# A change to a kernel

A Trainium2 kernel in raw Bass. Each change is traced through the code before it is run; then its result is given, and at the end why.

## The inputs

From the reference program:

~~~python
D_MODEL = 1024
BATCH = 1
SEQ = 512
DEPTH = 1
D_RNN = D_MODEL
N_LRU_BLOCKS = 16
LRU_BLOCK = D_RNN // N_LRU_BLOCKS
CONV_WIDTH = 4
LRU_C = 8.0
N_HEADS = 16
HEAD_DIM = 64
N_KV_GROUPS = 4
HEADS_PER_GROUP = N_HEADS // N_KV_GROUPS
D_ATTN = N_HEADS * HEAD_DIM
D_KV = N_KV_GROUPS * HEAD_DIM
CMP_LEN = 32
CMP_STRIDE = 16
CMP_HIDDEN = 256
SEL_LEN = 64
SEL_TOPK = 16
WINDOW = 512
Q_BLOCK = 64
FORCE_SCORE = 1e4
R_SEL = SEL_LEN // CMP_STRIDE
R_CMP = CMP_LEN // CMP_STRIDE
ALIBI_MAX_BIAS = 8.0
D_FF = 2816
D_PLE = 256
NORM_EPS = 1e-6
_IN_SIZES = (D_RNN, D_RNN, D_ATTN, D_KV, D_KV, D_KV, D_KV, D_KV, D_KV, 3 * N_HEADS, D_MODEL, D_MODEL)
D_IN = sum(_IN_SIZES)
IN_SPLITS = tuple(int(c) for c in np.cumsum(_IN_SIZES)[:-1])
DEPTH_2 = 2
CTX_LEN = 256
GRID_W = 64
N_HEADS_2 = 8
N_KV_HEADS = 2
GQA = N_HEADS_2 // N_KV_HEADS
ATTN_WIDTH = N_HEADS_2 * HEAD_DIM
KV_WIDTH = N_KV_HEADS * HEAD_DIM
WINDOW_2 = 128
ATTN_BLOCK = 128
ATTN_SCALE = HEAD_DIM ** -0.5
CHUNK = 128
def setup_inputs(seed=0):
    out = dict(first_inputs(seed))
    for name, value in second_inputs(seed + 1).items():
        if name != "x":
            out[name + "_2"] = value
    return out
def setup_inputs(seed=0):
    import zlib
    import numpy as np
    out = dict(_drawn_inputs(seed))
    spreads = {}
    factors = {'lru_ba': 7.438,
     'lru_bx': 5.674,
     'cmp_pos_k': 26.358,
     'cmp_pos_v': 3.229,
     'ple_b_gate': 23.205,
     'attn_sink_2': 46.497,
     'gm_bs_2': 23.555,
     'b_rg_2': 5.25,
     'b_re_2': 15.719,
     'ctx_2': 3.009}
    for name, (base, spread) in spreads.items():
        noise = np.random.default_rng([zlib.crc32(name.encode()), seed]).standard_normal(out[name].shape)
        drawn = base * np.exp(spread * noise) if base else spread * noise
        out[name] = jnp.asarray(drawn.astype(out[name].dtype))
    for name, factor in factors.items():
        out[name] = (out[name] * factor).astype(out[name].dtype)
    return out
~~~

## The kernel

This version passes the check below. Parts that the changes do not touch are left out, as marked.

~~~python
from contextlib import ExitStack, contextmanager
import itertools
import numpy as np
import concourse.bass as bass
from concourse import mybir
P = 128
F32 = mybir.dt.float32
U32 = mybir.dt.uint32
ALU = mybir.AluOpType
ACT = mybir.ActivationFunctionType
AX = mybir.AxisListType.X
D = 1024
KT = D // P
S = 512
ST = S // P
NHEAD, HD, NGRP = 16, 64, 4
# ... lines 17 to 29 left out
C = 256
T = S + C
TT = T // P
# ... lines 33 to 43 left out
        self.sem, self.base = sem, 0
    def wait(self, eng, n):
        eng.wait_ge(self.sem, n + self.base)
    def passed(self, n):
        self.base += n
class Ring:
    SLOTS, EARLY_SLOTS = 6, 4
    EARLY = 19
    WORDS = 4096
    def __init__(self, nc, ctx, chunks):
        self.buf = ctx.enter_context(nc.sbuf_tensor("weight_ring", [P, self.SLOTS, self.WORDS], F32))
        self.landed = [ctx.enter_context(nc.semaphore(f"weights_landed{s}")) for s in range(self.SLOTS)]
        self.chunks, self.loads, self.uses = chunks, 0, 0
# ... lines 57 to 68 left out
    def view(self, n, words=None):
        return self.buf[:, self.slot(n), 0:words or self.WORDS]
    def feed(self, sp, upto):
        while self.loads < min(upto, len(self.chunks)):
            n, src = self.loads, self.chunks[self.loads]
            words = int(np.prod(src.shape[1:]))
            dst = self.view(n, words)
            if len(src.shape) == 3:
                dst = dst.rearrange("p (a b) -> p a b", a=src.shape[1])
# ... lines 78 to 81 left out
    def take(self, eng, words=None, n=None):
        if n is None:
            n = self.uses
            self.uses += 1
        eng.wait_ge(self.landed[self.slot(n)], 16 * self.turn(n))
        return self.view(n, words)
    def used(self, sem, value, n=None):
        self.last_use[self.uses - 1 if n is None else n] = (sem, value)
# ... lines 90 to 94 left out
        def _(sp):
            for s in signals:
                sp.sem_inc(s.sem, 1)
# ... lines 98 to 108 left out
            def _(dve):
                c.nc.vector.memset(c.mean_w[:, :], 1.0 / D)
                if c.stat_count == 1:
                    c.nc.vector.memset(c.ones[:, :], 1.0)
                    c.nc.vector.memset(c.eps[:, :], EPS)
        yield
def project(nc, out, weights, rhs, tiles=KT):
    for k in range(tiles):
        last = nc.tensor.matmul(out, weights[:, k * P:(k + 1) * P], rhs(k), start=(k == 0), stop=(k == tiles - 1))
    return last
HALF, KH = S // 2, KT // 2
def half(h):
    return slice(h * HALF, (h + 1) * HALF)
FIRST, SIXTH, SEVENTH, FIFTH, WHOLE, FOURTH, THIRD = range(1, 8)
class Pairs:
    def __init__(self, c):
        sem = lambda n: Signal(c.sem(f"pair_{n}"))
# ... lines 126 to 149 stand in the diff
    v.tensor_tensor(f.T2, B22, f.T1, ALU.subtract)
    dve.drain()
    v.tensor_tensor(f.T4, f.T2, B21, ALU.subtract).then_inc(f.token_sums.sem, 1)
def weight_sums(c, pool, p, top, bottom):
    f, g = c.pairs, c.nc.gpsimd
    A11, A12, A21, A22 = top[:, 0:KH * P], top[:, KH * P:], bottom[:, 0:KH * P], bottom[:, KH * P:]
    if p >= 2:
        f.product.wait(pool, 7 * (p - 1))
    g.tensor_tensor(f.S1(p), A21, A22, ALU.add).then_inc(f.weight_sums.sem, 1)
    pool.drain()
    g.tensor_tensor(f.S2(p), f.S1(p), A11, ALU.subtract).then_inc(f.weight_sums.sem, 1)
    g.tensor_tensor(A21, A11, A21, ALU.subtract).then_inc(f.weight_sums.sem, 1)
    pool.drain()
# ... lines 163 to 178 stand in the diff
    if p >= 1:
        f.crossed.wait(pe, p)
# ... lines 181 to 186 stand in the diff
    product(f.bank5, f.S4(p), B22, starts=False)
def read_first(c, act, p, scale=1.0):
    f = c.pairs
    f.product.wait(act, 7 * p + FIRST)
# ... lines 191 to 215 stand in the diff
    squared, rooted, var_ready = c.ph[0], c.ph[2], c.sig("ln_var_ready")
    npiece = S // NORM_WIDTH
    cols = lambda i: slice(i * NORM_WIDTH, (i + 1) * NORM_WIDTH)
    with ExitStack() as ctx:
        SQ = ctx.enter_context(nc.sbuf_tensor("x_squared", [P, KT, S], F32))
        with nc.Block(no_gpsimd_drain=True) as block:
            @block.sync
            def _(sp):
# ... lines 224 to 226 left out
                for dst, src in c.const_loads:
                    sp.dma_start(dst, src).then_inc(c.consts_landed, 16)
# ... lines 229 to 232 left out
            def _(act):
# ... lines 234 to 237 left out
                for i in range(npiece):
                    var_ready.wait(act, i + 1)
# ... lines 240 to 242 left out
            def _(pe):
                for i in range(npiece):
                    squared.wait(pe, i + 1)
                    for k in range(KT):
                        last = nc.tensor.matmul(ps[:, i, 0:NORM_WIDTH], c.mean_w[:, :], SQ[:, k, cols(i)],
                                                start=(k == 0), stop=(k == KT - 1))
                    last.then_inc(var_ready.sem, 1)
# ... lines 250 to 262 left out
def recurrent_mixer(c):
    nc, H, Y, ps, ring = c.nc, c.H, c.Y, c.ps, c.ring
    with ExitStack() as ctx:
        def sb(name, shape):
            return ctx.enter_context(nc.sbuf_tensor(name, shape, F32))
        sem = c.sem
# ... lines 269 to 285 left out
        z_read = sem("rnn_z_read")
# ... lines 287 to 290 left out
        at = {step: p for p, step in enumerate(order)}
        after = {j: order[at["gate", j] + 1] for j in range(KT)}
# ... lines 293 to 312 left out
        with nc.Block(no_gpsimd_drain=True) as block:
            @block.gpsimd
            def _(pool):
                nc.gpsimd.memset(WG[:], 0.0).then_inc(zeroed, 1)
                for p, step in enumerate(order):
                    (n, t), (m, u) = halves(*step)
                    weight_sums(c, pool, p, wide(n)(ring.take(pool, n=n))[t], wide(m)(ring.take(pool, n=m))[u])
            @block.tensor
            def _(pe):
                for n in range(KT + 1):
                    ring.uses += 1
                def pair(step):
# ... lines 325 to 331 stand in the diff
                    if kind == "gate":
                        ring.used(f.product.sem, 7 * (at[step] + 1), n=j)
                        if j == 0:
                            pe.wait_ge(gates_w, 64)
# ... lines 336 to 341 left out
                f.whole_read.wait(pe, len(order) - 1)
# ... lines 343 to 346 left out
            def _(act):
                def copy_whole(step):
                    kind, j = step
                    f.product.wait(act, 7 * at[step] + WHOLE)
                    if kind == "conv" and j >= 2:
                        act.wait_ge(xc_ready, j - 1)
                    nc.scalar.copy(outputs(*step)[0][:, half(0)], f.bank1(at[step])).then_inc(f.whole_read.sem, 1)
# ... lines 354 to 358 left out
                nc.scalar.copy(XR[:, 0, CONV - 1:], ps[:, 7, :]).then_inc(z_read, 1)
# ... lines 360 to 388 left out
            def _(dve):
# ... lines 390 to 405 left out
                def inner(step):
                    to = outputs(*step)
# ... lines 408 to 410 left out
                def outer(step):
                    to = outputs(*step)
# ... lines 413 to 455 left out
            def _(sp):
                sp.wait_ge(zeroed, 1)
                for g, w in enumerate((c.ios["lru_wa"], c.ios["lru_wx"])):
                    for h in range(2):
                        sp.dma_start(WG[64 * h:64 * h + 64, g, :, 64 * h:64 * h + 64],
                                     w.rearrange("(t h) d e -> h d t e", h=2)[h]).then_inc(gates_w, 16)
                ring.feed(sp, ring.uses + Ring.EARLY_SLOTS)
# ... lines 463 to 468 left out
    nc, H, ps, ring, Q, KK = c.nc, c.H, c.ps, c.ring, c.Q, c.KK
    with ExitStack() as ctx:
        def sb(name, shape):
            return ctx.enter_context(nc.sbuf_tensor(name, shape, F32))
# ... lines 473 to 480 left out
        z_ready, z_read = c.att_z_ready, c.sem("att_z_read")
# ... lines 482 to 614 left out
    nc, ps, Q, H, ring = c.nc, c.ps, c.Q, c.H, c.ring
# ... lines 616 to 625 left out
            def _(sp):
                sp.dma_start(PC[:, :, :], c.ios["cmp_bias"]).then_inc(bias_in, 16)
                sp.dma_start(MASK[:, :, :], c.ios["cmp_mask"]).then_inc(mask_in, 16)
                for h in range(3):
                    sp.dma_start(c.bias[:, h, :], c.ios["causal_bias"][h]).then_inc(c.bias_in[h], 16)
# ... lines 631 to 703 left out
def done(r, tiles):
    return r == tiles
# ... lines 706 to 708 left out
    nc, ps, Q, KK = c.nc, c.ps, c.Q, c.KK
    with ExitStack() as ctx:
        def sb(name, shape):
            return ctx.enter_context(nc.sbuf_tensor(name, shape, F32))
        BIAS, bias_in, ring = c.bias, c.bias_in, c.ring
# ... lines 714 to 716 left out
        by_tile = o_read, = [c.sig("attn_o_read")]
# ... lines 718 to 732 left out
            def _(sp):
                ring.feed(sp, c.early_chunk + Ring.SLOTS)
                for h in range(3, NHEAD):
                    m_ready.wait(sp, ((h - 3) // 2 * UNITS + UNITS - 1) * 4 + (2 if (h - 3) % 2 == 0 else 4))
                    sp.dma_start(BIAS[:, h % 3, :], c.ios["causal_bias"][h]).then_inc(bias_in[h % 3], 16)
# ... lines 738 to 861 left out
        last = c.nc.tensor.matmul(out, c.mean_w[:, :], squares[:, k], start=(k == 0), stop=(k == KT - 1))
# ... lines 863 to 868 left out
        last = v.scalar_tensor_tensor(out=out[:, k], in0=src[:, k, half(h)], scalar=c.vec(gain, k),
                                      in1=c.rstd[:, half(h)], op0=ALU.mult, op1=ALU.mult)
# ... lines 871 to 876 left out
    nc, ps, ring, H, X, Y, Q = c.nc, c.ps, c.ring, c.H, c.X, c.Y, c.Q
# ... lines 878 to 881 left out
        z_ready, z_read, y_ready = (c.sig(f"project_{n}").sem for n in ("z_ready", "z_read", "added"))
        squared, rooted, finished, var_ready = c.ph[0], c.ph[2], c.ph[3], c.sig("ln_var_ready")
# ... lines 884 to 983 left out
            def _(sp):
                ring.feed(sp, ring.uses + Ring.SLOTS)
# ... lines 986 to 999 left out
    nc, ps, ring, H = c.nc, c.ps, c.ring, c.H
# ... lines 1001 to 1004 left out
        U3 = ctx.enter_context(nc.sbuf_tensor("ffn_sum3", [P, HALF], F32))
        z_ready, silu_ready, a_ready = c.sem("ffn_z_ready"), c.sem("ffn_silu_ready"), c.sem("ffn_hidden_ready")
        o_ready = c.sem("ffn_out_ready")
        cond_in, cond_silu, ada_used = c.sem("conditions_landed"), c.sem("conditions_silu"), c.sem("ada_chunks_used")
        token_sums, weight_sums, first_copied = c.pairs.token_sums, c.pairs.weight_sums, c.pairs.first_read
        diagonal, crossed = c.pairs.diagonal, c.pairs.crossed
        token_sums.passed(1)
        zeros_in = c.x_in
        squared, rooted, finished, var_ready = c.ph[0], c.ph[2], c.ph[3], c.sig("ln_var_ready")
# ... lines 1014 to 1018 left out
        at = {which: ring.uses + n for n, which in enumerate(order)}
        PLAIN = 2
        B11, B12, B21, B22 = H[:, 0:KH, half(0)], H[:, 0:KH, half(1)], H[:, KH:KT, half(0)], H[:, KH:KT, half(1)]
        scratch = out.rearrange("p k t -> p (k t)")
        T1, T2, T4 = (scratch[:, n * KH * HALF:(n + 1) * KH * HALF].rearrange("p (k t) -> p k t", k=KH) for n in range(3))
        T3 = B12
        tail = scratch[:, 3 * KH * HALF:]
        U2 = lambda p: tail[:, (p % 2) * HALF:(p % 2 + 1) * HALF]
        UP = tail[:, 2 * HALF:4 * HALF]
        slot = lambda n: c.X[:, 2 * n:2 * n + 2, S:T]
        S1, S2, S4 = (lambda p: slot(2 * p % 3)), (lambda p: slot(3)), (lambda p: slot((2 * p + 1) % 3))
        in_slot = lambda s: lambda k: s[:, k // 2, (k % 2) * P:(k % 2 + 1) * P]
        in_chunk = lambda w: lambda k: w[:, k * P:(k + 1) * P]
        COPIED, SIX, WHOLE, SEVEN, FIVE, FOUR, LAST = range(1, 8)
# ... lines 1033 to 1266 left out
def per_layer_embedding(c):
    nc, ps, ring, X = c.nc, c.ps, c.ring, c.X
    with ExitStack() as ctx:
        PT_ = ctx.enter_context(nc.sbuf_tensor("ple_p", [P, 2, S], F32))
        SG = ctx.enter_context(nc.sbuf_tensor("ple_gate", [P, KT, S], F32))
        p_in, z_ready, s_ready, t_ready, added = (c.spare.pop() for _ in range(5))
# ... lines 1273 to 1292 left out
            def _(act):
                for j in range(KT):
                    z_ready.wait(act, j + 1)
                    nc.scalar.activation(SG[:, j, :], ps[:, j % 4, :], ACT.Sigmoid, bias=c.vec("ple_b", j))\
                        .then_inc(s_ready.sem, 1)
# ... lines 1298 to 1307 left out
            def _(sp):
                sp.dma_start(PT_[:, :, :], c.ios["pT"].rearrange("(k p) t -> p k t", p=P)).then_inc(p_in.sem, 16)
                sp.dma_start(X[:, :, S:T], c.ios["ctxT"].rearrange("(k p) t -> p k t", p=P)).then_inc(c.x_in, 16)
                ring.feed(sp, ring.uses + Ring.SLOTS)
                sp.wait_ge(c.x_in, 32)
# ... lines 1313 to 1316 left out
NPIECE = 384
H2_ORDER = [h for t in range(4) for h in (t, 4 + t)]
U_AT = {0: 1, S: S + 2}
UW = T + 3
# ... lines 1321 to 1327 left out
        self.tiles = self.cols // P
# ... lines 1329 to 1336 left out
SLOTS = max(u.most * u.cap for u in UNITS)
# ... lines 1338 to 1345 left out
NK = KAT["half"].stop
# ... lines 1347 to 1350 left out
    for a, b, i, at, mask in ((0, 1, 1, 128, 0), (1, 0, 1, 128, 0), (0, 1, 2, 256, 384), (1, 0, 2, 256, 384)))
def window_steps(with_context):
# ... lines 1353 to 1355 left out
    for k, (segs, prods) in enumerate(WIN_STEPS):
        a, at = segs[0][0], 768 if k < 2 else 0
        i = ST + k // 2
        out.append((segs[:1] + [(a, i, at, 256, 384)] + segs[1:], prods + [(a, i, at, S, C)]))
    return out
def second_chunks(ios):
    out = []
    for l in range(NL):
# ... lines 1364 to 1370 stand in the diff
    return out
def expert_chunks(ios, l, e):
    at = slice(l * NEXP + e, l * NEXP + e + 1) if isinstance(e, int) else bass.ds(e + l * NEXP, 1)
    up = [ios[n][at].rearrange("e (h p c) n -> p (e h) (c n)", h=2, c=4) for n in ("w1", "w3")]
    return up + [ios["w2"][at].rearrange("e (g p c) n -> p (e g) (c n)", g=2, c=2)]
def second_setup(c):
    c.signals = {}
    c.spare = []
# ... lines 1379 to 1390 left out
        def _(dve):
            for k in range(KT):
                for v, (at, width) in enumerate(parts):
                    nc.vector.tensor_scalar(HX[:, k, at:at + width], c.X[:, k, at:at + width],
                                            c.mod[:, l, 8 * (n + 1) + k, v:v + 1], c.mod[:, l, 8 * n + k, v:v + 1],
                                            ALU.mult, ALU.add)
def mixer_inputs(c, l, HX, MIX, K, VG, parts):
    nc, ps, ring = c.nc, c.ps, c.ring
    last_layer = l == NL - 1
    whole = [(0, S)] if last_layer else [(0, NPIECE), (NPIECE, NPIECE)]
    ntok = (S if last_layer else T) // P
    with ExitStack() as ctx:
        def sb(name, shape):
            return ctx.enter_context(nc.sbuf_tensor(f"{name}_{l}", shape, F32))
        UP, CX = sb("conv_in", [P, 2, UW]), sb("conv_cx", [P, 2, T])
        COS, SIN, ROT = sb("rope_cos", [P, S]), sb("rope_sin", [P, S]), sb("rope_rot", [P, P])
        WS, BS, CW = sb("gm_w", [P, 4, P]), sb("gm_b", [P, 2, P]), sb("conv2_w", [P, 2, 3])
        BN, MV, RV = sb("gm_bn", [P, TT, 6]), sb("gm_mean_var", [P, TT, 2]), sb("gm_rstd", [P, TT, 2])
        consts, z_ready, z_read = c.sig("stage_transfers_landed"), c.sig("mix2_z_ready"), c.sig("mix2_z_read")
        nat_ready, nat_read = c.sig("mix2_nat_ready"), c.sig("mix2_nat_read")
# ... lines 1411 to 1438 stand in the diff
                    n = NPIECE if i < ntok else P
                    for k in range(KT):
# ... lines 1441 to 1482 stand in the diff
                    sp.dma_start(dst, c.ios[src]).then_inc(consts.sem, 16)
                sp.dma_start(WS[:, :, :], c.ios["gm_w"][l]).then_inc(consts.sem, 16)
                sp.dma_start(BS[:, :, :], c.ios["gm_b"][l]).then_inc(consts.sem, 16)
                sp.dma_start(CW[:, :, :], c.ios["conv2"][l]).then_inc(consts.sem, 16)
                ring.feed(sp, ring.uses + Ring.SLOTS)
            @block.scalar
            def _(act):
                for i in range(TT):
                    nat_ready.wait(act, i + 1)
                    last = nc.scalar.copy(VG[:, i, 0:P], ps[:, 4 + i % 2, 0:P])
# ... lines 1493 to 1515 stand in the diff
                nat_read.wait(dve, TT)
                for i in range(ntok):
                    v.bn_stats(BN[:, i, :], VG[:, i, P:])
                dve.drain()
                for i in range(ntok):
                    v.bn_aggr(MV[:, i, :], BN[:, i, :])
                dve.drain()
# ... lines 1523 to 1583 stand in the diff
    width = T if l < NL - 1 else S
    with ExitStack() as ctx:
        def sb(name, shape):
            return ctx.enter_context(nc.sbuf_tensor(f"{name}_{l}", shape, F32))
        MASK, SINK, LEAST = sb("win_mask", [P, 1024]), sb("win_sink", [P, H2]), sb("win_minus_sink", [P, H2])
        PR, PT = sb("win_probs", [P, 2, 1408]), sb("win_turned", [P, 2, 1408])
        NM, RS, ES, SC = (sb(f"win_{n}", [P, 2, 4]) for n in ("negmax", "sum", "sink_exp", "scale"))
        SUNK = sb("win_step_sinks", [P, 4, len(plan), len(plan[0][0])])
        consts, sunk = c.sig("win_consts_landed"), c.sig("attn_pool_done")
# ... lines 1593 to 1612 left out
        with nc.Block(no_gpsimd_drain=True) as block:
            @block.sync
            def _(sp):
                sp.dma_start(MASK[:, :], c.ios["win_mask"]).then_inc(consts.sem, 16)
                sp.dma_start(SINK[:, :], c.ios["sink"][l]).then_inc(consts.sem, 16)
# ... lines 1618 to 1731 left out
    nc, ps, ring = c.nc, c.ps, c.ring
    with ExitStack() as ctx:
        Z = ctx.enter_context(nc.sbuf_tensor(f"mix2_out_{l}", [P, 4, S], F32))
        z_ready, z_read, added = c.sig("project_z_ready"), c.sig("project_z_read"), c.sig("project_added")
        pieces = [(k, v, at, n) for k in range(KT) for v, (at, n) in enumerate(parts)]
# ... lines 1737 to 1762 left out
            def _(dve):
                for u, (tile, v, at, n) in enumerate(pieces):
                    z_read.wait(dve, u + 1)
                    x = c.X[:, tile, at:at + n]
                    nc.vector.scalar_tensor_tensor(out=x, in0=x, scalar=ALPHA, in1=Z[:, u % 4, 0:n],
                                                   op0=ALU.mult, op1=ALU.add).then_inc(added.sem, 1)
            @block.sync
            def _(sp):
                ring.feed(sp, ring.uses + Ring.SLOTS)
# ... lines 1772 to 1774 left out
    nc, ps, X = c.nc, c.ps, c.X
# ... lines 1776 to 1779 left out
    squared, var_ready = c.sig("ln_squared"), c.sig("ln_var_ready")
# ... lines 1781 to 1789 left out
        def sb(name, shape):
            c.stat_count = c.stat_count + 1
            return ctx.enter_context(nc.sbuf_tensor(f"{name}{c.stat_count}", shape, F32))
        VAR = sb("ln_var", [P, 2, T])
        HX, l, which = modulated
# ... lines 1795 to 1797 left out
        scale_of = lambda k, i: c.mod[:, l, 8 * (which + 1) + k, group(i):group(i) + 1]
# ... lines 1799 to 1906 left out
        def sb(name, shape):
            return ctx.enter_context(c.nc.sbuf_tensor(f"{name}_{l}", shape, F32))
# ... lines 1909 to 1913 left out
        self.consts = c.sig("route_consts_landed")
# ... lines 1915 to 1917 left out
        for dst, src in ((self.WR[:, :, :], ios["w_router"][self.l].rearrange("(k p) n -> p k n", p=P)),
                         (self.BR[:, :], ios["b_router"][self.l]), (self.TRI[:, :], ios["earlier"]),
                         (self.K32[:, :], ios["router_consts"][self.l]), (self.IDS[:, :], ios["token_ids"][self.l])):
            sp.dma_start(dst, src).then_inc(self.consts.sem, 16)
def route(c, l, router, R, nt):
    nc, ps, units_of = c.nc, c.ps, UNITS[l]
    cap, nblk, steps = units_of.cap, units_of.most, units_of.steps
    with ExitStack() as ctx:
        def sb(name, shape, dt=F32):
            return ctx.enter_context(nc.sbuf_tensor(f"{name}_{l}", shape, dt))
# ... lines 1928 to 1949 left out
            def _(sp):
                for b in range(3):
                    router.stored[b].wait(sp, 16 * len(range(b, nt, 3)))
# ... lines 1953 to 1987 left out
            def _(act):
                to_exp.wait(act, 1)
                nc.scalar.activation(GE[:, 0:nt, :], GE[:, 0:nt, :], ACT.Exp)
                nc.scalar.activation(V1[:, 3, 0, 0:nt], V1[:, 2, 0, 0:nt], ACT.Exp).then_inc(exped.sem, 1)
# ... lines 1992 to 2080 left out
                v.scalar_tensor_tensor(out=single, in0=units, scalar=1.0, in1=const("inner"), op0=ALU.is_le, op1=ALU.mult)
# ... lines 2082 to 2086 left out
                v.tensor_tensor(several, const("inner"), single, ALU.subtract)
# ... lines 2088 to 2185 left out
                v.tensor_scalar(R.index[:, 0:nblk], ps[:, 5, 0:nblk], const("half"), None, ALU.add).then_inc(placed.sem, 1)
# ... lines 2187 to 2210 left out
        def sb(name, shape, dt, ctx=ctx):
            return ctx.enter_context(c.nc.sbuf_tensor(f"{name}_{l}", shape, dt))
        self.slot, self.gate = sb("slots", [P, 2, TT], U32), sb("expert_gates", [P, 2, TT], F32)
# ... lines 2214 to 2219 left out
    nc, ps, ring = c.nc, c.ps, c.ring
    units = UNITS[l]
    cap, groups, cols, tiles = units.cap, units.groups, units.cols, units.tiles
    quarters, hidden_rows = groups == 4, slice(0, 2 * units.cap)
    with ExitStack() as ctx:
        def sb(name, shape, dt=F32):
            return ctx.enter_context(nc.sbuf_tensor(f"{name}_{l}", shape, dt))
# ... lines 2227 to 2424 left out
                def place(parts):
                    at = slice(parts[0] * Ring.WORDS // 4, (parts[-1] + 1) * Ring.WORDS // 4)
                    last = v.tensor_copy(THIRD[:, 0, at], THIRD[:, 3, at])
                    if parts[-1] == 3:
                        last.then_inc(third_copied.sem, 1)
# ... lines 2430 to 2491 left out
    nc, ps, X = c.nc, c.ps, c.X
# ... lines 2493 to 2498 left out
    turned, added = c.sig("combine_turned"), c.sig("combine_added")
    mean_ready, centred = c.sig("ln_mean_ready"), c.sig("ln_centred")
    squared, var_ready = c.sig("ln_squared"), c.sig("ln_var_ready")
    rooted, scaled, shifted = c.ph[1], c.ph[2], c.ph[3]
    with ExitStack() as ctx:
        def sb(name, shape):
            c.stat_count = c.stat_count + 1
            return ctx.enter_context(nc.sbuf_tensor(f"{name}{c.stat_count}", shape, F32))
# ... lines 2507 to 2514 left out
        scale_of = lambda k, i: c.mod[:, to, 8 * (which + 1) + k, group(i):group(i) + 1]
# ... lines 2516 to 2651 left out
        def _(dve):
            nc.vector.memset(c.mean_w[:, :], 1.0 / D)
    def sb(name, shape, l, stack):
        return stack.enter_context(nc.sbuf_tensor(f"{name}_{l}", shape, F32))
    def mixer_buffers(l):
        outer, inner = ExitStack(), ExitStack()
# ... lines 2658 to 2662 left out
        parts = both if l < NL - 1 else seq
# ... lines 2664 to 2694 left out
def second_arrays(np_, a, arrays, tiles):
# ... lines 2696 to 2717 left out
    consts = np_.zeros((NL, P, NK), np_.float32)
# ... lines 2719 to 2754 left out
    def tiles(name, at, n):
        return ios[name][at:at + n].rearrange("t p w -> p t w")
# ... lines 2757 to 2768 left out
def build_program(nc, ios):
    with ExitStack() as ctx:
        c = Core()
        c.nc, c.ios = nc, ios
        def sb(name, shape, dt=F32):
            return ctx.enter_context(nc.sbuf_tensor(name, shape, dt))
        def sem(name):
            return ctx.enter_context(nc.semaphore(name))
        c.sem = sem
        c.sb = sb
        c.ring = Ring(nc, ctx, chunk_list(ios))
        c.ps = ctx.enter_context(nc.psum_tensor("psum", [P, 8, 512], F32))
# ... lines 2781 to 2786 left out
        c.att_z_ready, c.gm_ready = sem("att_z_ready"), sem("attn_gates_projected")
        c.w2_landed, c.out_read, c.x_in = sem("cmp_w2_landed"), sem("ffn_out_read"), sem("context_landed")
        c.ph = [Signal(sem(f"{name}")) for name in
                ("stage_squares_or_tiles", "stage_partial_sums", "stage_means", "stage_inverse")]
        c.const_loads = [(c.ident[:, :], ios["ident"]), (c.vecs[:, :, :], ios["vecs"])]
# ... lines 2792 to 2797 stand in the diff
            c.H = fsb("normed", [P, KT, S])
            with ExitStack() as mixers:
                c.Y = fsb("mixed", [P, KT, S], mixers)
                with stat_buffers(c):
# ... lines 2802 to 2826 left out
    def tiles(w):
        k, f = w.shape
        return _np.ascontiguousarray(w.reshape(k // P, P, f // P, P).transpose(2, 1, 0, 3)).reshape(f // P, P, k)
# ... lines 2830 to 2893 left out
~~~

## The check

Each version is built for the chip and then run in the instruction-level simulator with its race detector on. The run must end, and the outputs must be finite and agree with the reference within bounds. A version can fail by a data race, a semaphore race, a deadlock, NaN or inf, wrong values, a read of memory that it has not written, or a refusal by the build. The simulator fills memory that was never written with NaN and refuses most reads of bytes that still belong to an earlier tile. The race detector takes semaphore waits and drains, with what follows from them, as order. Queue order serves between TensorE's matmuls and transposes, except in the row-tile case below; on another engine it does not order a compute instruction's write after an earlier compute instruction's read, whatever the distance. It also counts as data races, when nothing orders them, two engines on one PSUM bank and 32-partition quadrant, reads included; two matmuls from different row tiles of one tiling mode into one bank and quadrant; and two Pool instructions in which different Q7 cores both read or both write the same 16 partitions, the cores being counted from each operand's start partition. A wait on an engine's compute instruction covers its earlier compute instructions. Most reads of SBUF or PSUM bytes last written under another tensor's name are refused, padding included.

## Change 1, to the kernel above

~~~diff
--- before.py
+++ after.py
@@ -126,24 +126,32 @@
         self.product, self.token_sums, self.weight_sums = sem("products"), sem("token_sums"), sem("weight_sums")
         self.first_read, self.whole_read = sem("first_read"), sem("whole_read")
         self.diagonal, self.crossed = sem("diagonal"), sem("crossed")
-        spare, ps = c.ring.buf[:, Ring.EARLY_SLOTS:, :], c.ps
-        sums = spare[:, 1, :].rearrange("p (n k t) -> p n k t", n=4, k=KH)
-        self.T1, self.T2, self.T3, self.T4 = (sums[:, n] for n in range(4))
-        piece = lambda at, n: spare[:, 0, at:at + n]
-        self.S1, self.S2, self.S4 = (lambda p, n=n: piece((3 * (p % 2) + n) * KH * P, KH * P) for n in range(3))
-        self.U2 = lambda p: piece(6 * KH * P + (p % 2) * HALF, HALF)
-        self.U3 = piece(6 * KH * P + 2 * HALF, HALF)
-        self.bank6, self.bank7, self.bank5, self.bank4 = (ps[:, n, 0:HALF] for n in range(4))
-        self.bank1 = lambda p: ps[:, 4 + p % 2, 0:HALF]
+    def place(self, c, width, first_banks, banks, sums, weights, outer, inner):
+        self.width, self.depth = width, len(first_banks)
+        self.tight = banks[0] == banks[3]
+        self.bank1 = lambda p: c.ps[:, first_banks[p % len(first_banks)], 0:width]
+        self.bank6, self.bank7, self.bank5, self.bank4 = (c.ps[:, n, 0:width] for n in banks)
+        self.T1, self.T2, self.T3, self.T4 = sums
+        self.S1, self.S2, self.S4 = (lambda p, n=n: weights[(3 * p + n) % len(weights)] for n in range(3))
+        self.U2, self.U3 = (lambda p: outer[p % 2]), inner
+    def half(self, h):
+        return slice(h * self.width, (h + 1) * self.width)
+    def quarters(self, x):
+        h0, h1 = self.half(0), self.half(1)
+        return x[:, 0:KH, h0], x[:, 0:KH, h1], x[:, KH:KT, h0], x[:, KH:KT, h1]
     def passed(self, n):
         for x, each in ((self.product, 7), (self.weight_sums, 4), (self.first_read, 1), (self.whole_read, 1),
                         (self.diagonal, 1), (self.crossed, 1)):
             x.passed(each * n)
-def quarters(x):
-    return x[:, 0:KH, half(0)], x[:, 0:KH, half(1)], x[:, KH:KT, half(0)], x[:, KH:KT, half(1)]
+def early_pairs(c):
+    spare, each = c.ring.buf[:, Ring.EARLY_SLOTS:, :], KH * P
+    sums = spare[:, 1, :].rearrange("p (n k t) -> p n k t", n=4, k=KH)
+    piece = lambda at, n: spare[:, 0, at:at + n]
+    c.pairs.place(c, HALF, (4, 5), (0, 1, 2, 3), [sums[:, n] for n in range(4)], [piece(n * each, each) for n in range(6)],
+                  [piece(6 * each + n * HALF, HALF) for n in range(2)], piece(6 * each + 2 * HALF, HALF))
 def token_sums(c, dve, x):
     f, v = c.pairs, c.nc.vector
-    B11, B12, B21, B22 = quarters(x)
+    B11, B12, B21, B22 = f.quarters(x)
     v.tensor_tensor(f.T1, B12, B11, ALU.subtract)
     v.tensor_tensor(f.T3, B22, B12, ALU.subtract)
     dve.drain()
@@ -163,16 +171,20 @@
     g.tensor_tensor(f.S4(p), A12, f.S2(p), ALU.subtract).then_inc(f.weight_sums.sem, 1)
 def pair_products(c, pe, p, top, bottom, x):
     f = c.pairs
-    B11, B12, B21, B22 = quarters(x)
+    B11, B12, B21, B22 = f.quarters(x)
     def product(to, weights, rhs, starts=True, stops=True):
         for k in range(KH):
             last = c.nc.tensor.matmul(to, weights[:, k * P:(k + 1) * P], rhs[:, k], start=(starts and k == 0),
                                       stop=(stops and k == KH - 1), skip_group_check=not (starts and stops))
         last.then_inc(f.product.sem, 1)
-    if p >= 2:
-        f.whole_read.wait(pe, p - 1)
+    if p >= f.depth:
+        f.whole_read.wait(pe, p - f.depth + 1)
     product(f.bank1(p), top[:, 0:KH * P], B11, stops=False)
+    if p == 0:
+        f.token_sums.wait(pe, 1)
     f.weight_sums.wait(pe, 4 * p + 2)
+    if p >= 1 and f.tight:
+        f.crossed.wait(pe, p)
     product(f.bank6, f.S2(p), f.T2)
     f.weight_sums.wait(pe, 4 * p + 3)
     product(f.bank7, bottom[:, 0:KH * P], f.T3)
@@ -181,6 +193,8 @@
     product(f.bank5, f.S1(p), f.T1, stops=False)
     f.first_read.wait(pe, p + 1)
     product(f.bank1(p), top[:, KH * P:], B21, starts=False)
+    if f.tight:
+        f.diagonal.wait(pe, p + 1)
     product(f.bank4, bottom[:, KH * P:], f.T4)
     f.diagonal.wait(pe, p + 1)
     f.weight_sums.wait(pe, 4 * p + 4)
@@ -191,25 +205,28 @@
     if p >= 2:
         f.crossed.wait(act, p - 1)
     c.nc.scalar.mul(f.U2(p), f.bank1(p), scale).then_inc(f.first_read.sem, 1)
+def sum_to(c, to, bank, scale, added):
+    for dst, a, b in (to if isinstance(to, list) else [(to, 0, c.pairs.width)]):
+        last = c.nc.vector.scalar_tensor_tensor(out=dst, in0=bank[:, a:b], scalar=scale, in1=added[:, a:b],
+                                                op0=ALU.mult, op1=ALU.add)
+    return last
 def inner_sums(c, dve, p, to22, scale=1.0):
-    f, v = c.pairs, c.nc.vector
+    f = c.pairs
     f.first_read.wait(dve, p + 1)
     f.product.wait(dve, 7 * p + SIXTH)
-    v.scalar_tensor_tensor(out=f.U2(p), in0=f.bank6, scalar=scale, in1=f.U2(p), op0=ALU.mult, op1=ALU.add)
+    sum_to(c, f.U2(p), f.bank6, scale, f.U2(p))
     dve.drain()
     f.product.wait(dve, 7 * p + SEVENTH)
-    v.scalar_tensor_tensor(out=f.U3, in0=f.bank7, scalar=scale, in1=f.U2(p), op0=ALU.mult, op1=ALU.add)
+    sum_to(c, f.U3, f.bank7, scale, f.U2(p))
     dve.drain()
     f.product.wait(dve, 7 * p + FIFTH)
-    v.scalar_tensor_tensor(out=to22, in0=f.bank5, scalar=scale, in1=f.U3, op0=ALU.mult, op1=ALU.add)\
-        .then_inc(f.diagonal.sem, 1)
+    sum_to(c, to22, f.bank5, scale, f.U3).then_inc(f.diagonal.sem, 1)
 def outer_sums(c, dve, p, to21, to12, scale=1.0):
-    f, v = c.pairs, c.nc.vector
+    f = c.pairs
     f.product.wait(dve, 7 * p + FOURTH)
-    v.scalar_tensor_tensor(out=to21, in0=f.bank4, scalar=-scale, in1=f.U3, op0=ALU.mult, op1=ALU.add)
+    sum_to(c, to21, f.bank4, -scale, f.U3)
     f.product.wait(dve, 7 * p + THIRD)
-    v.scalar_tensor_tensor(out=to12, in0=f.bank5, scalar=scale, in1=f.U2(p), op0=ALU.mult, op1=ALU.add)\
-        .then_inc(f.crossed.sem, 1)
+    sum_to(c, to12, f.bank5, scale, f.U2(p)).then_inc(f.crossed.sem, 1)
 NORM_WIDTH = 256
 def norm_and_start(c, ios):
     nc, ps, X, H = c.nc, c.ps, c.X, c.H
@@ -325,7 +342,6 @@
                     (n, t), (m, u) = halves(*step)
                     pair_products(c, pe, at[step], wide(n)(ring.take(pe, n=n))[t], wide(m)(ring.take(pe, n=m))[u], H)
                 project(nc, ps[:, 7, :], wide(0)(ring.take(pe, n=0))[0], lambda k: H[:, k, :]).then_inc(c.att_z_ready, 1)
-                f.token_sums.wait(pe, 1)
                 for step in order:
                     kind, j = step
                     pair(step)
@@ -1364,7 +1380,7 @@
         def tiles(name, at, n, per):
             return ios[name][per * l + at:per * l + at + n].rearrange("t p w -> p t w")
         out += [ios["w_nat2"][l].rearrange("(k p) n -> p k n", p=P)]
-        out += [tiles("w_in2", 0, 4, 13), tiles("w_in2", 4, 4, 13), tiles("w_in2", 8, 4, 13), tiles("w_in2", 12, 1, 13)]
+        out += [tiles("w_in2", 12, 1, 13), tiles("w_in2", 8, 4, 13), tiles("w_in2", 0, 4, 13), tiles("w_in2", 4, 4, 13)]
         out += [tiles("w_out2", 0, 4, KT), tiles("w_out2", 4, 4, KT)]
         for e in FIXED:
             out += expert_chunks(ios, l, e)
@@ -1411,28 +1427,52 @@
         rot_ready, rot_read = c.sig("mix2_rot_ready"), c.sig("mix2_rot_read")
         var_ready, root_ready = c.sig("mix2_var_ready"), c.sig("mix2_root_ready")
         v_ready, gm_ready = c.sig("mix2_v_ready"), c.sig("mix2_gm_ready")
-        def place(tile, at, n):
+        width = (S if last_layer else T) // 2
+        keys = whole + [(S, C)] if last_layer else whole
+        PAIRS = (8, 10, 0, 2, 4, 6)
+        f, each, nrot = c.pairs, KH * width, 5
+        at_nat, at_keys, at_in = ring.uses, ring.uses + 1, ring.uses + 2
+        slots, cursor = (ring.view(at_nat), ring.view(at_keys)), [0, 0]
+        def piece(r, n):
+            cursor[r] += n
+            assert cursor[r] <= Ring.WORDS
+            return slots[r][:, cursor[r] - n:cursor[r]]
+        by_tile = lambda x: x.rearrange("p (k t) -> p k t", k=KH)
+        T1, T2, T4 = (by_tile(piece(r, each)) for r in (0, 0, 1))
+        formed = [piece(0 if cursor[0] + KH * P <= Ring.WORDS else 1, KH * P) for n in range(6)]
+        inner = piece(1, width)
+        if last_layer:
+            outer = [piece(1, width) for n in range(2)]
+        else:
+            own = sb("pair_sums", [P, 2, width])
+            outer = [own[:, n, :] for n in range(2)]
+        f.place(c, width, (0,), (1, 2, 3, 1), (T1, T2, HX[:, 0:KH, width:2 * width], T4), formed, outer, inner)
+        in_pair = lambda w, tile: (w[:, tile % 4], w[:, tile % 4 + 1])
+        four = lambda w: w.rearrange("p (s w) -> p s w", s=4)
+        def row(tile, h):
+            at = h * width
             if tile < 2:
                 out = []
                 for start, end in ((0, S), (S, T)):
-                    a, b = max(at, start), min(at + n, end)
+                    a, b = max(at, start), min(at + width, end)
                     if a < b:
                         out.append((UP[:, tile, U_AT[start] + a - start:U_AT[start] + b - start], a - at, b - at))
                 return out
-            if tile < 4:
-                return [(CX[:, tile - 2, at:at + n], 0, n)]
-            if tile < 12:
-                return [(MIX[:, tile if tile < 8 else tile - 8, at:at + n], 0, n)]
-            return [(K[:, at:at + n], 0, n)]
-        pieces = [(tile, at, n) for tile in range(13)
-                  for at, n in (whole + [(S, C)] if tile == 12 and last_layer else whole)]
-        nrot = 5
-        upto = lambda tile: sum(1 for p in pieces if p[0] < tile)
-        NBANK = 3
+            if tile in (2, 3, 6, 7):
+                return [(CX[:, tile % 2, at:at + width], 0, width)]
+            return [(MIX[:, tile if tile < 8 else tile - 8, at:at + width], 0, width)]
+        scale_of = lambda tile: HD ** -0.5 if tile >= 8 else 1.0
         with nc.Block(no_gpsimd_drain=True) as block:
+            @block.gpsimd
+            def _(pool):
+                nat_read.wait(pool, TT)
+                z_read.wait(pool, len(keys))
+                for p, tile in enumerate(PAIRS):
+                    weight_sums(c, pool, p, *in_pair(four(ring.take(pool, n=at_in + p // 2)), tile))
             @block.tensor
             def _(pe):
-                w = ring.take(pe, KT * NPIECE).rearrange("p (k n) -> p k n", k=KT)
+                ring.uses += 5
+                w = ring.take(pe, KT * NPIECE, n=at_nat).rearrange("p (k n) -> p k n", k=KT)
                 for i in range(TT):
                     if i >= 2:
                         nat_read.wait(pe, i - 1)
@@ -1441,42 +1481,41 @@
                         last = nc.tensor.matmul(ps[:, 4 + i % 2, 0:n], HX[:, k, i * P:(i + 1) * P], w[:, k, 0:n],
                                                 start=(k == 0), stop=(k == KT - 1))
                     last.then_inc(nat_ready.sem, 1)
-                ring.used(nat_ready.sem, nat_ready.base + TT)
-                def rotate(j):
-                    z_read.wait(pe, upto(9 + j))
-                    if j >= 2:
-                        rot_read.wait(pe, j - 1)
+                w = ring.take(pe, KT * P, n=at_keys)
+                for u, (at, n) in enumerate(keys):
+                    project(nc, ps[:, u, 0:n], w, lambda k: HX[:, k, at:at + n]).then_inc(z_ready.sem, 1)
+                v_ready.wait(pe, 1)
+                nat_read.wait(pe, TT)
+                consts.wait(pe, 16 * 6)
+                for h in range(2):
+                    for i in range(ntok):
+                        for g in (2 * h, 2 * h + 1):
+                            bank, to = (4 + h, i * P) if i < ST else (6, h * C + (i - ST) * P)
+                            last = nc.tensor.matmul(ps[64 * (g % 2):64 * (g % 2) + 64, bank, to:to + P],
+                                                    VG[:, i, P + g * 64:P + (g + 1) * 64], WS[:, g, :],
+                                                    start=True, stop=True)
+                last.then_inc(gm_ready.sem, 1)
+                def rotate(m, j):
+                    if j < 4:
+                        f.whole_read.wait(pe, j // 2 + 1)
+                        f.crossed.wait(pe, j // 2 + 1)
+                    else:
+                        v_ready.wait(pe, 2)
+                    if m >= 2:
+                        rot_read.wait(pe, m - 1)
                     src = MIX[:, j, 0:S] if j < 4 else K[:, 0:S]
-                    nc.tensor.matmul(ps[:, 6 + j % 2, :], ROT[:, :], src, start=True, stop=True)\
+                    nc.tensor.matmul(ps[:, 6 + m % 2, :], ROT[:, :], src, start=True, stop=True)\
                         .then_inc(rot_ready.sem, 1)
-                chunk_of = None
-                for u, (tile, at, n) in enumerate(pieces):
-                    if tile // 4 != chunk_of:
-                        if chunk_of is not None:
-                            ring.used(z_ready.sem, z_ready.base + u)
-                        chunk_of = tile // 4
-                        w = ring.take(pe, KT * P * (4 if tile < 12 else 1)).rearrange("p (s w) -> p s w", w=KT * P)
-                    if tile >= 10 and at == 0:
-                        rotate(tile - 10)
-                    if tile == 8 and at == 0:
-                        v_ready.wait(pe, 1)
-                        nat_read.wait(pe, TT)
-                        consts.wait(pe, 16 * 6)
-                        for h in range(2):
-                            for i in range(ntok):
-                                for g in (2 * h, 2 * h + 1):
-                                    bank, to = (4 + h, i * P) if i < ST else (3, h * C + (i - ST) * P)
-                                    last = nc.tensor.matmul(ps[64 * (g % 2):64 * (g % 2) + 64, bank, to:to + P],
-                                                            VG[:, i, P + g * 64:P + (g + 1) * 64], WS[:, g, :],
-                                                            start=True, stop=True)
-                        last.then_inc(gm_ready.sem, 1)
-                    if u >= NBANK:
-                        z_read.wait(pe, u - NBANK + 1)
-                    project(nc, ps[:, u % NBANK, 0:n], w[:, tile % 4], lambda k: HX[:, k, at:at + n])\
-                        .then_inc(z_ready.sem, 1)
-                ring.used(z_ready.sem, z_ready.base + len(pieces))
-                for j in (3, 4):
-                    rotate(j)
+                z_read.wait(pe, len(keys))
+                for p, tile in enumerate(PAIRS):
+                    pair_products(c, pe, p, *in_pair(four(ring.take(pe, n=at_in + p // 2)), tile), HX)
+                    for m, j in ((), ((0, 4),), ((1, 0), (2, 1)), ((3, 2), (4, 3)), (), ())[p]:
+                        rotate(m, j)
+                done = lambda n: (f.product.sem, f.product.base + 7 * n)
+                for i in range(3):
+                    ring.used(*done(2 * i + 2), n=at_in + i)
+                for n in (at_nat, at_keys):
+                    ring.used(*done(len(PAIRS)), n=n)
             @block.sync
             def _(sp):
                 for dst, src in ((COS[:, :], "rope_cos"), (SIN[:, :], "rope_sin"), (ROT[:, :], "rope_rot")):
@@ -1493,23 +1532,30 @@
                     if i < ntok:
                         last = nc.scalar.activation(VG[:, i, P:], ps[:, 4 + i % 2, P:NPIECE], ACT.Gelu_apprx_tanh)
                     last.then_inc(nat_read.sem, 1)
-                for u, (tile, at, n) in enumerate(pieces):
-                    if u == upto(3):
-                        var_ready.wait(act, 1)
-                        nc.scalar.activation(RV[:, 0:ntok, 1], RV[:, 0:ntok, 0], ACT.Sqrt).then_inc(root_ready.sem, 1)
+                var_ready.wait(act, 1)
+                nc.scalar.activation(RV[:, 0:ntok, 1], RV[:, 0:ntok, 0], ACT.Sqrt).then_inc(root_ready.sem, 1)
+                for u, (at, n) in enumerate(keys):
                     z_ready.wait(act, u + 1)
-                    for dst, a, b in place(tile, at, n):
-                        src = ps[:, u % NBANK, a:b]
-                        if 8 <= tile < 12:
-                            last = nc.scalar.mul(dst, src, HD ** -0.5)
-                        elif tile in (6, 7):
-                            last = nc.scalar.activation(dst, src, ACT.Gelu_apprx_tanh)
-                        else:
-                            last = nc.scalar.copy(dst, src)
-                    last.then_inc(z_read.sem, 1)
+                    nc.scalar.copy(K[:, at:at + n], ps[:, u, 0:n]).then_inc(z_read.sem, 1)
+                for p, tile in enumerate(PAIRS):
+                    read_first(c, act, p, scale_of(tile))
+                    f.product.wait(act, 7 * p + WHOLE)
+                    if tile in (2, 6):
+                        f.diagonal.wait(act, p + 1)
+                    (dst, _, _), = row(tile, 0)
+                    if tile == 6:
+                        last = nc.scalar.activation(dst, f.bank1(p), ACT.Gelu_apprx_tanh)
+                    else:
+                        last = nc.scalar.mul(dst, f.bank1(p), scale_of(tile))
+                    last.then_inc(f.whole_read.sem, 1)
+                f.crossed.wait(act, len(PAIRS))
+                nc.scalar.activation(CX[:, 0, width:2 * width], CX[:, 0, width:2 * width], ACT.Gelu_apprx_tanh)
+                nc.scalar.activation(CX[:, 1, 0:2 * width], CX[:, 1, 0:2 * width], ACT.Gelu_apprx_tanh)\
+                    .then_inc(z_read.sem, 1)
             @block.vector
             def _(dve):
                 v = nc.vector
+                B11, B12, B21, B22 = f.quarters(HX)
                 consts.wait(dve, 16 * 6)
                 for at in (0, S + 1, UW - 1):
                     v.memset(UP[:, :, at:at + 1], 0.0)
@@ -1523,61 +1569,93 @@
                 v.tensor_scalar(MV[:, 0:ntok, 1], MV[:, 0:ntok, 1], EPS, None, ALU.add)
                 dve.drain()
                 v.reciprocal(RV[:, 0:ntok, 0], MV[:, 0:ntok, 1]).then_inc(var_ready.sem, 1)
+                v.tensor_tensor(f.T1, B12, B11, ALU.subtract)
                 root_ready.wait(dve, 1)
                 for i in range(ntok):
                     last = v.tensor_scalar(VG[:, i, P:], VG[:, i, P:], MV[:, i, 0:1], RV[:, i, 1:2],
                                            ALU.subtract, ALU.mult)
                 last.then_inc(v_ready.sem, 1)
-                z_read.wait(dve, upto(6))
-                for start, width in parts:
-                    up = UP[:, :, U_AT[start]:U_AT[start] + width]
-                    v.tensor_tensor(up, up, CX[:, :, start:start + width], ALU.mult)
-                dve.drain()
+                dve.drain()
+                v.tensor_tensor(f.T2, B22, f.T1, ALU.subtract)
+                z_read.wait(dve, len(keys))
+                v.tensor_tensor(f.T3, B22, B12, ALU.subtract)
+                dve.drain()
+                v.tensor_tensor(f.T4, f.T2, B21, ALU.subtract).then_inc(f.token_sums.sem, 1)
+                gm_ready.wait(dve, 1)
                 for h in range(2):
-                    for start, width in parts:
-                        at, acc = U_AT[start], CX[:, h, start:start + width]
-                        v.tensor_scalar(acc, UP[:, h, at - 1:at - 1 + width], CW[:, h, 0:1], None, ALU.mult)
+                    for start, n in parts:
+                        if start < ntok * P:
+                            s = MIX[:, 6 + h, start:start + n].rearrange("p (i t) -> p i t", t=P)
+                            src = ps[:, 4 + h, :] if start == 0 else ps[:, 6, h * C:(h + 1) * C]
+                            last = v.tensor_tensor(s, src.rearrange("p (i t) -> p i t", t=P),
+                                                   BS[:, h, :].unsqueeze(1).broadcast_to([P, n // P, P]), ALU.add)
+                last.then_inc(v_ready.sem, 1)
+                def inner_of(p):
+                    inner_sums(c, dve, p, row(PAIRS[p] + 1, 1), scale_of(PAIRS[p]))
+                def outer_of(p):
+                    outer_sums(c, dve, p, row(PAIRS[p] + 1, 0), row(PAIRS[p], 1), scale_of(PAIRS[p]))
+                def rotated(m, j):
+                    x = MIX[:, j, 0:S] if j < 4 else K[:, 0:S]
+                    rot_ready.wait(dve, m + 1)
+                    v.tensor_tensor(x, x, COS[:, :], ALU.mult)
+                    v.tensor_tensor(CX[:, m % 2, 0:S], ps[:, 6 + m % 2, :], SIN[:, :], ALU.mult)\
+                        .then_inc(rot_read.sem, 1)
+                    dve.drain()
+                    v.tensor_tensor(x, x, CX[:, m % 2, 0:S], ALU.add)
+                def short_conv(h):
+                    for start, n in parts:
+                        at, acc = U_AT[start], CX[:, h, start:start + n]
+                        v.tensor_scalar(acc, UP[:, h, at - 1:at - 1 + n], CW[:, h, 0:1], None, ALU.mult)
                         for t in (1, 2):
                             dve.drain()
-                            v.scalar_tensor_tensor(out=acc, in0=UP[:, h, at - 1 + t:at - 1 + t + width],
+                            v.scalar_tensor_tensor(out=acc, in0=UP[:, h, at - 1 + t:at - 1 + t + n],
                                                    scalar=CW[:, h, t:t + 1], in1=acc, op0=ALU.mult, op1=ALU.add)
-                        dve.drain()
-                        y = MIX[:, 4 + h, start:start + width]
-                        v.tensor_tensor(y, y, acc, ALU.mult)
-                dve.drain()
-                z_read.wait(dve, upto(8))
-                gm_ready.wait(dve, 1)
-                for h in range(2):
-                    for n, (start, width) in enumerate(parts):
-                        if start < ntok * P:
-                            chunks = width // P
-                            s = CX[:, h, start:start + width].rearrange("p (i t) -> p i t", t=P)
-                            src = ps[:, 4 + h, :] if start == 0 else ps[:, 3, h * C:(h + 1) * C]
-                            v.tensor_tensor(s, src.rearrange("p (i t) -> p i t", t=P),
-                                            BS[:, h, :].unsqueeze(1).broadcast_to([P, chunks, P]), ALU.add)
-                dve.drain()
-                for h in range(2):
-                    for start, width in parts:
-                        y = MIX[:, 6 + h, start:start + width]
-                        v.tensor_tensor(y, y, CX[:, h, start:start + width], ALU.mult)
-                dve.drain()
-                for j in range(nrot):
-                    x = MIX[:, j, 0:S] if j < 4 else K[:, 0:S]
-                    rot_ready.wait(dve, j + 1)
-                    v.tensor_tensor(x, x, COS[:, :], ALU.mult)
-                    v.tensor_tensor(CX[:, j % 2, 0:S], ps[:, 6 + j % 2, :], SIN[:, :], ALU.mult)\
-                        .then_inc(rot_read.sem, 1)
-                    dve.drain()
-                    v.tensor_tensor(x, x, CX[:, j % 2, 0:S], ALU.add)
+                def times(tile):
+                    for h in range(2):
+                        for start, n in parts:
+                            y = MIX[:, tile + h, start:start + n]
+                            v.tensor_tensor(y, y, CX[:, h, start:start + n], ALU.mult)
+                inner_of(0)
+                outer_of(0)
+                inner_of(1)
+                outer_of(1)
+                rotated(0, 4)
+                inner_of(2)
+                rotated(1, 0)
+                rotated(2, 1)
+                outer_of(2)
+                rotated(3, 2)
+                rotated(4, 3)
+                inner_of(3)
+                outer_of(3)
+                dve.drain()
+                f.whole_read.wait(dve, 4)
+                for start, n in parts:
+                    up = UP[:, :, U_AT[start]:U_AT[start] + n]
+                    v.tensor_tensor(up, up, CX[:, :, start:start + n], ALU.mult)
+                dve.drain()
+                short_conv(0)
+                inner_of(4)
+                short_conv(1)
+                outer_of(4)
+                dve.drain()
+                f.whole_read.wait(dve, 5)
+                times(4)
+                inner_of(5)
+                outer_of(5)
+                z_read.wait(dve, len(keys) + 1)
+                times(6)
         consts.passed(16 * 6)
-        z_ready.passed(len(pieces))
-        z_read.passed(len(pieces))
+        z_ready.passed(len(keys))
+        z_read.passed(len(keys) + 1)
         nat_ready.passed(TT)
         nat_read.passed(TT)
         rot_ready.passed(nrot)
         rot_read.passed(nrot)
-        for s in (var_ready, root_ready, v_ready, gm_ready):
+        for s in (var_ready, root_ready, gm_ready, f.token_sums):
             s.passed(1)
+        v_ready.passed(2)
+        f.passed(len(PAIRS))
 def window_attention(c, l, MIX, K, VG):
     nc, ps = c.nc, c.ps
     plan = window_steps(l < NL - 1)
@@ -2792,6 +2870,7 @@
         c.mod = sb("modulations", [P, NL, 48, 2])
         second_setup(c)
         c.pairs = Pairs(c)
+        early_pairs(c)
         with ExitStack() as first:
             def fsb(name, shape, stack=first):
                 return stack.enter_context(nc.sbuf_tensor(name, shape, F32))
~~~

### Trace

1. The diff, in order.
- `Pairs`: buffers, banks and width move into `place`; `early_pairs` supplies the old values.
- `pair_products`: `depth`, `tight`, a token wait at p=0, a crossed wait and a diagonal wait.
- `sum_to` replaces the direct sums and accepts a list of destinations.
- Recurrent mixer: its token wait moves into `pair_products`.
- `second_chunks`: order becomes nat, tile 12, tiles 8-11, 0-3, 4-7.
- `mixer_inputs`: six paired products, new scratch in two ring slots, `pair_sums`, a Pool program, and PE, ACT and DVE programs reordered. It touches PSUM banks 0-7, `MIX`, `CX`, `UP`, `HX`, and the signals product, weight_sums, first_read, whole_read, diagonal, crossed, z, nat, rot, v and gm.
- `build_program`: calls `early_pairs(c)`.

2. Does the early use keep its meaning? `early_pairs` gives first banks (4, 5), so `depth` is 2, and `p >= f.depth` with `p - f.depth + 1` equals the old `p >= 2`, `p - 1`. Banks (0, 1, 2, 3) make `tight` false. Six weight pieces indexed by `(3 * p + n) % 6` equal the old `3 * (p % 2) + n`. The token wait at p=0 now stands after the product of A11 with B11, which reads no T buffer, and before bank6, which reads T2. Same addresses, same order.

3. Does the scratch fit in the slots? Layer 0: width 384, each 1536. Slot 0 holds T1 and T2 (3072), then two formed pieces (4096). Slot 1 holds T4 (1536), four formed pieces (3584) and inner (3968). Layer 1: width 256, each 1024. Slot 0 holds 2048 plus four pieces, 4096; slot 1 holds 1024 + 1024 + 256 + 512 = 2816. Every assertion holds. `pair_sums` adds 2 x 384 x 4 = 3072 bytes in layer 0; a total cannot be formed from the printed lines.

4. Can scratch overwrite weights still being read? DVE writes T1 after `nat_read.wait(dve, TT)`, which follows the last nat matmul. T4 and T3 come after `z_read.wait(dve, len(keys))`, which follows the key projection. Pool takes both waits before forming sums. T3 overwrites B12 of `HX`; T1 has read B12, a drain stands between, and the products use only B11, B21, B22 and the sums. `ring.used` for both scratch slots is product 42, so a refill comes last.

5. Do chunk indices agree? `at_in + p // 2` for PAIRS (8, 10, 0, 2, 4, 6) gives tiles 8-11, 0-3, 4-7, matching the new chunk order. `tile % 4` gives 0, 2, 0, 2, 0, 2 with the partner at +1. These match.

6. Are the tight banks safe? bank6 and bank4 are both bank 1. FOURTH waits `f.diagonal.wait(pe, p + 1)`, posted by DVE after it read bank6. The next SIXTH waits `f.crossed.wait(pe, p)`, after bank4 was read. Bank 0 is reused after `whole_read` p. The Trainium skill's PSUM page states that two engines on one bank and quadrant at once collide; these waits keep DVE and ACT reads apart from PE writes.

7. Are gm and rotation banks apart? gm uses banks 4, 5 and 6 after `nat_read.wait(pe, TT)`. DVE reads them and posts v_ready 2. `rotate(0, 4)` waits v_ready 2 before writing bank 6. m=2 waits rot_read 1, m=3 waits 2, m=4 waits 3. No overlap.

8. Does CX reuse stay ordered? Rotation scratch is `CX[:, m % 2, 0:S]`, and tiles 2 and 3 (p=3) are also stored in CX. ACT's whole copy for tile 2 waits `f.diagonal.wait(act, p + 1)`, that is 4, posted by `inner_of(3)`. DVE runs `rotated(4, 3)` before `inner_of(3)`, whose drains cover the last CX reads. So DVE requires all five rotations before diagonal 4. When does PE supply them?

9. PE runs, per p, `pair_products(...)` and only then `rotate(m, j)` for entry [p] of `((), ((0, 4),), ((1, 0), (2, 1)), ((3, 2), (4, 3)), (), ())`.
- p=0: no rotation. Diagonal 1 and crossed 1 come from `inner_of(0)` and `outer_of(0)`.
- p=1: products need diagonal 2 from `inner_of(1)`, then `rotate(0, 4)` posts rot_ready 1. DVE reaches `rotated(0, 4)` after `outer_of(1)`, so it proceeds.
- p=2: FOURTH needs diagonal 3. DVE does `inner_of(2)` before `rotated(1, 0)`, so diagonal 3 arrives. Products finish; `rotate(1, 0)` and `rotate(2, 1)` post rot_ready 2 and 3. DVE finishes both and then `outer_of(2)`, crossed 3.
- p=3: whole_read 3 and crossed 3 are met, and SIXTH, SEVENTH, FIFTH and WHOLE issue. FOURTH is behind `if f.tight: f.diagonal.wait(pe, p + 1)`, value 4.

10. Who posts diagonal 4? Only `sum_to(c, to22, ...).then_inc(f.diagonal.sem, 1)` inside `inner_of(3)`. The DVE text after `outer_of(2)` is `rotated(3, 2)`, `rotated(4, 3)`, `inner_of(3)`. `rotated(3, 2)` executes `rot_ready.wait(dve, m + 1)`, value 4. rot_ready has reached 3, and the fourth increment is PE's `rotate(3, 2)`, issued after `pair_products` for p=3. PE waits on DVE for diagonal 4, and DVE waits on PE for rot_ready 4. The untight `f.diagonal.wait(pe, p + 1)` before THIRD would close the same cycle.

11. Could leftover counts open it? rot_ready is relative to its base, PE alone posts it here, and `rot_ready.passed(nrot)` matches five per layer. The pair signals' bases after the feed-forward stage lie in lines left out. A stale base there could loosen diagonal, but nothing printed shows one, so no outcome rests on it. ACT cannot help: its p=3 copy also waits for diagonal 4.

12. Remaining places. The later order (`short_conv`, `times(4)`, p=4, p=5, `times(6)`) has drains and whole_read waits ahead of its reads, and is never reached in layer 0. List destinations from `row` occur for tiles 0 and 1 only; `(dst, _, _), = row(tile, 0)` gets one entry, since half 0 ends at 384 or 256, below S.

13. Weighing: the banks, scratch and indices close. The cycle of steps 9 and 10 depends on no timing and is met in the first layer's input stage, at the fourth pair. The forecast is that the run stops with PE and DVE waiting for each other.

Verdict before the run: it deadlocks (chance of passing: 3 in 100).

### Result

The version deadlocked.

~~~text
DeadlockException: Deadlock detected!
simulate(): machine quiescent with 25 timeline(s) still parked — deadlock:
  Core 0: PE waits for DVE, DVE waits for PE.
  The program has branches, so an instruction said to be still to come may never run.
  Core 0: PE is stuck at I-7649 (Matmult, kernel.py:177): pair_diagonal (Sem123) is 42 and must be >= 43. DVE I-7937 (TensorScalarPtr, kernel.py:210) would add 1, but comes 13 instructions after I-7920, where DVE is stuck; 8 more instructions would add to it.
  Core 0: DVE is stuck at I-7920 (TensorTenso
~~~

## Trying a fix

Step 10 found it: PE at I-7649 needs diagonal 43 (base 39, fourth pair), and DVE at I-7920 precedes I-7937 in `rotated(3, 2)`; the message is cut there. Rotations must be issued before pair 3. Separately, refilling `at_keys` at product 42 races DVE's last reads of U3 and U2.

~~~diff
--- before.py
+++ after.py
@@ -1510,5 +1510,5 @@
                 for p, tile in enumerate(PAIRS):
                     pair_products(c, pe, p, *in_pair(four(ring.take(pe, n=at_in + p // 2)), tile), HX)
-                    for m, j in ((), ((0, 4),), ((1, 0), (2, 1)), ((3, 2), (4, 3)), (), ())[p]:
+                    for m, j in ((), ((0, 4),), ((1, 0), (2, 1), (3, 2), (4, 3)), (), (), ())[p]:
                         rotate(m, j)
                 done = lambda n: (f.product.sem, f.product.base + 7 * n)
@@ -1516,5 +1516,5 @@
                     ring.used(*done(2 * i + 2), n=at_in + i)
                 for n in (at_nat, at_keys):
-                    ring.used(*done(len(PAIRS)), n=n)
+                    ring.used(f.crossed.sem, f.crossed.base + len(PAIRS), n=n)
             @block.sync
             def _(sp):
~~~

Rotations 3 and 4 need only whole_read 2, crossed 2 and rot_read 2 and 3, all posted before DVE waits for them, so the cycle opens and `CX` is free before `inner_of(3)`. Crossed 6 follows product 42 and the last DVE reads, so the scratch refill is ordered. No space is added. The remaining risk is in never reached stages: pairs 4 and 5, layer 1, and counts or aliases in left-out lines. Chance of passing: 77 in 100.

The patched version passed the check.

The pass confirms that issuing all five rotations before pair 3 opens the cycle; the patched version was not run on a chip. The patch cures the fault. Its cost in order is small: pair 3's first product now follows rot_read 3, and the products after it already did so through crossed 3. The release hunk was not tested alone, and how `feed` waits is left out. It also delays `at_nat`, which product 42 already covers. "U3 and U2" holds for layer 1; in layer 0 U2 lies in `pair_sums`.

## Why change 1 failed

The deciding rule is from the code: each in-order engine stood before the increment that the other needed. Before the change no such cycle could form. The projection products waited for ACT's reads, and none waited for an increment that DVE posts behind a rotation that PE had still to issue. The Trainium skill's page on debugging hangs lists unsatisfiable semaphore waits as a cause of hangs, so a chip would hang too (not run).

The trace in hindsight. The forecast was right. Steps 9 and 10 decided it, with the right pair and both waits. Step 4 is false where it says that the release of both scratch slots "is product 42, so a refill comes last". Slot `at_keys` also holds U3, and in layer 1 both U2 pieces. DVE's `outer_of(5)` reads U3 after product 41 and U2 after 42, so a refill released at 42 is not ordered after those reads. The trace missed this second fault; no run showed it, since the deadlock came first, and `feed`'s wait is left out. The patched version releases both slots on crossed 6. Step 12 is also wrong in saying that list destinations from `row` occur for tiles 0 and 1 only: `row` returns a list for every tile, and only tiles 0 and 1 can get two entries. This does not touch the outcome. Step 13 repeats the error of step 4 where it says that the scratch closes. The result settles step 11: the diagonal count was not loosened by a stale base. Step 11 rested on left-out lines and said so.

To carry over. When work is interleaved between two engines' loops, write both orders side by side and check that the increment each wait needs does not stand behind a wait of the other engine for something that this engine posts only after its own wait. When scratch lives in a ring slot, release the slot on an increment that is ordered after every engine's last access to it; the last matmul serves only where it is ordered after them all.
